# A change to a kernel

A Trainium2 kernel in raw Bass. Each change is traced through the code before it is run; then its result is given, and at the end why.

## The inputs

From the reference program:

~~~python
D_MODEL = 1024
BATCH = 1
SEQ = 512
DEPTH = 2
N_MIXERS = 2
SSM_GROUP = 16
SSM_GROUPS = D_MODEL // SSM_GROUP
SSM_STATE = 64
CONV_WIDTH = 3
FFN_HIDDEN = ((8 * D_MODEL + 3 * 256 - 1) // (3 * 256)) * 256
N_SSM_LAYERS = (DEPTH + 1) // 2
N_CONV_LAYERS = DEPTH // 2
RMS_EPS = 1e-6
DT_MIN = 1e-3
DT_MAX = 1e-1
N_ATTN_LAYERS = (DEPTH + 1) // 2
N_HGRN_LAYERS = DEPTH // 2
ATTN_HEAD_DIM = 64
ATTN_HEADS = D_MODEL // ATTN_HEAD_DIM
DILATED_PATTERNS = ((128, 1), (512, 4), (2048, 16))
N_GROUPS = len(DILATED_PATTERNS)
ROPE_THETA = 10000.0
HGRN_EXPAND = 128
HGRN_HEADS = D_MODEL // HGRN_EXPAND
HGRN_DK = HGRN_EXPAND
HGRN_DV = D_MODEL // HGRN_HEADS
HGRN_CHUNK = 64
D_FF = 4 * D_MODEL
LN_EPS = 1e-5
DEEPNORM_ALPHA = (2 * DEPTH) ** 0.25
DEEPNORM_BETA = (8 * DEPTH) ** -0.25
F32 = jnp.float32
_drawn_inputs = setup_inputs
def setup_inputs(seed=0):
    out = dict(first_inputs(seed))
    for name, value in second_inputs(seed + 1).items():
        if name != "x":
            out[name + "_2"] = value
    return out
def setup_inputs(seed=0):
    import zlib
    import numpy as np
    out = dict(_drawn_inputs(seed))
    spreads = {}
    factors = {'norm1_g': 4.498,
     'norm2_g': 6.319,
     'b_ada': 2.91,
     'ssm_a_re': 64.0,
     'ssm_a_im': 47.384,
     'ssm_log_step': 55.64,
     'ssm_b_re': 64.0,
     'ssm_b_im': 64.0,
     'ssm_c_re': 64.0,
     'ssm_c_im': 64.0,
     'final_g': 2.819,
     'hgrn_norm_g_2': 24.077,
     'lb_logits_2': 8.0}
    for name, (base, spread) in spreads.items():
        noise = np.random.default_rng([zlib.crc32(name.encode()), seed]).standard_normal(out[name].shape)
        drawn = base * np.exp(spread * noise) if base else spread * noise
        out[name] = __import__('jax').numpy.asarray(drawn.astype(out[name].dtype))
    for name, factor in factors.items():
        out[name] = (out[name] * factor).astype(out[name].dtype)
    return out
~~~

## The kernel

This version passes the check below. Parts that the changes do not touch are left out, as marked.

~~~python
import itertools
import math
from contextlib import ExitStack
import numpy as np
from concourse import mybir
from concourse.alu_op_type import AluOpType as ALU
F32 = mybir.dt.float32
F32R = mybir.dt.float32r
BF16 = mybir.dt.bfloat16
I32 = mybir.dt.int32
ACT = mybir.ActivationFunctionType
AX = mybir.AxisListType
P = 128
D = 1024
T = 512
KT = D // P
HALF = 4 * 512
# ... lines 18 to 20 left out
CL = 8
NC_S5 = T // CL
ALPHA = 4 ** 0.25
# ... lines 24 to 30 stand in the diff
P_FFN_A = P_SSM + 4
P_CONV = P_FFN_A + 17
P_CONVO = P_CONV + 8
P_FFN_B = P_CONVO + 2
P_ATTN = P_FFN_B + 17
P_ATTNO = P_ATTN + 24
P_FFN_C = P_ATTNO + 2
P_HGRN = P_FFN_C + 16
P_HGRNO = P_HGRN + 10
P_FFN_D = P_HGRNO + 2
N_PAIRS = P_FFN_D + 16
def hgrn_parts(un):
    p = P_HGRN
# ... lines 44 to 54 left out
def half(h):
    return slice(h * H2, (h + 1) * H2)
def first_halved(n):
    return 6 if n == 1 else 4
def tiles_done(n, k, h):
    f = first_halved(n)
    before = 0 if n == 1 else 10 + 12 * (n - 2)
    return before + (k + 1 if k < f else f + h * (KT - f) + k - f + 1)
# ... lines 63 to 66 left out
    before = 0 if n == 1 else 7 + 9 * (n - 2)
# ... lines 68 to 70 left out
def normed_done(n, k, h):
    return 16 * (n - 1) + 8 * h + k + 1
def norm_bank(n, h):
    return 4 * ((LAST[n] + 1 + h) % 2)
def half_width(p):
    if P_CONV <= p < P_CONVO:
        return (4 * 384, 4 * 384)
    if P_ATTN <= p < P_ATTNO:
        return (4 * 384, 4 * 384)
    if P_HGRN <= p < P_HGRNO:
        return (2048, 2048) if p in (P_HGRN, P_HGRNO - 1) else (1024, 1024)
    if p in (P_FFN_A + 15, P_FFN_A + 16, P_FFN_B + 15, P_FFN_B + 16):
        return (2048, 1024)
    return (2048, 2048)
def build(nc, xT, xU, cT, cC, adap, adaw, bada, norms, s5a, s5bc, s5d, wstream, convw, lnp, hgn, lbl,
          rot, masks, hmask, consts, jsel, gsel, out):
    with ExitStack() as ctx:
        masks = masks.bitcast(BF16)
        def sem(name):
            return ctx.enter_context(nc.semaphore(name))
# ... lines 91 to 114 stand in the diff
        Ft = sb("Ft", [P, 2, 2, 4, 8, 16], c=s5)
        etmp = sb("etmp", [P, 2, 8, 4, 16], c=s5)
        ftmp = sb("ftmp", [P, 2, 4, 8, 16], c=s5)
        nC = sb("nC", [P, 2, 32, 16], c=s5)
        Bb = sb("Bb", [P, 2, 2, 64], c=s5)
        pad = sb("pad", [P, 384], c=s5)
        AB_U = sb("AB_U", [P, 8, 16], c=s5)
        S5A = sb("S5A", [P, 3, 32], c=s5)
        BM = sb("BM", [P, 2, 64], c=s5)
        prmi = sb("prmi", [P, 32], I32, c=s5)
        XU = sb("XU", [P, 64, NC_S5], c=s5)
        BC = sb("BC", [P, 4, 32, 16], c=s5)
        RHO = sb("RHO", [P, 32, NC_S5], c=s5)
        CS = sb("CS", [P, 2, 32, NC_S5], c=s5)
        bada_s = sb("bada_s", [P, 48], c=s5)
        cs = sb("cs", [P, KT], c=s5)
        csb = sb("csb", [P, KT, 32], c=s5)
        arow = sb("arow", [P, T], c=s5)
        PH = sb("PH", [P, 7, 32], c=s5)
        SH = sb("SH", [P, 7, 32], c=s5)
        ct = sb("ct", [P, 2 * T], c=s5)
        GS = sb("GS", [P, P + 8], c=s5)
        ABg = sb("ABg", [P, 8, 16], c=s5)
        JS = sb("JS", [1, 8, P], c=s5)
        prm = sb("prm", [P, 24, 32], c=s5)
        AP_ = sb("AP_", [P, 2, 9, 32], c=s5)
        QP = sb("QP", [P, 2, 8, 32], c=s5)
        AB_f = sb("AB_f", [P, 2, KT], c=s5)
        FT = sb("FT", [P, 2, 4, P], c=s5)
        Kf = sb("Kf", [P, 8, 64], c=s5)
        u_s = sb("u_s", [P, 2, T], c=s5)
        U_s = sb("U_s", [P, 2, 8, NC_S5], c=s5)
        rt = sb("rt", [P, 2, 4 * NC_S5], c=s5)
        Xin = sb("Xin", [P, 2, 4, NC_S5 + 1], c=s5)
        Yi = sb("Yi", [P, 8, 4, 16], c=s5)
# ... lines 150 to 155 stand in the diff
        Wl = sb("Wl", [P, 2, 2 * HALF], F32R, c=ws)
        ws.close()
        WhA, WlA, QKb = [], [], []
        for w, name in ((WhA, "WhA"), (WlA, "WlA")):
            for s in range(2):
                w.append(sb(name + str(s), [P, 8 * 384], F32R))
                QKb.append(sb(name + "_QK" + str(s), [P, 2, T]))
        tmp = sb("tmp", [P, 4, T])
        nv = sb("nv", [P, 3, T])
        mu = sb("mu", [P, T])
        SQA = nv[:, 1, :]
        at = ExitStack()
# ... lines 168 to 173 left out
        swp = (mu, Rn)
        Pr = (nv[:, 0, :], nv[:, 1, :])
        PT = (nv[:, 2, :], sq[:, 0, :])
        V0T = sq[:, 1, :]
# ... lines 178 to 183 left out
        Hq = (HQ, sq[:, 1, :])
# ... lines 185 to 194 left out
        Hr = (Rn, HS1)
# ... lines 196 to 200 left out
        CVb = sb("CVb", [P, 2 + T], c=cv)
        adab = sb("adab", [P, 2, HALF], c=cv)
# ... lines 203 to 208 stand in the diff
        ada_pe, rho_done = sem("ada_pe"), sem("rho_done")
        x_in = sem("x_in")
        xu_in = sem("xu_in")
        late_in = sem("late_in")
        raw_in = [sem("raw_in0"), sem("raw_in1")]
        ada2_in = [sem("ada2_in0"), sem("ada2_in1")]
        ada2_used, c2_in, c2_act = sem("ada2_used"), sem("c2_in"), sem("c2_act")
        split_h = sem("split_h")
        split_l = sem("split_l")
        acc_ready = sem("acc_ready")
        free_act = sem("free_act")
        free_dve = sem("free_dve")
        out_done = sem("out_done")
        v_ord = sem("v_ord")
        a_ord = sem("a_ord")
        nm_x = sem("nm_x")
# ... lines 225 to 233 left out
        nm_l = sem("nm_l")
# ... lines 235 to 254 left out
        hid_l = sem("hid_l")
        at_s = {n: sem("at_" + n) for n in (
            "swap",
            "qf",
            "swf",
            "qk",
            "v0t",
# ... lines 262 to 280 left out
        def w_high(p, h, n):
            return w_part(Wh, WhA, p, h, n)
        def w_low(p, h, n):
            return w_part(Wl, WlA, p, h, n)
# ... lines 285 to 327 left out
        HID = {"A": 0, "CV": 22, "B": 30, "C": 52, "D": 84}
        @block.sync
        def _(sp):
            sp.dma_start(S5A[:, :, :], s5a).then_inc(s5a_in, 16)
            sp.dma_start(cs[:, :], cC).then_inc(c_in, 16)
            sp.dma_start(X[:, :, :], xT).then_inc(x_in, 16)
            sp.dma_start(cst[:, 0:3 * P], consts[:, :]).then_inc(cst_in, 16)
            for a in range(2):
                sp.dma_start(raw[:, a, :], adap[a]).then_inc(raw_in[a], 16)
            sp.dma_start(BC[:, :, :, :], s5bc).then_inc(bc_in, 16)
            for i in range(4):
                sp.dma_start(ada_land[i][:, :], adap[2 + i]).then_inc(land_in[i], 16)
            for dst, src in ((BM[:, :, :], hmask[:, 4 * P + T:].rearrange("p (x n) -> p x n", x=2)), (NRM[:, :, :], norms), (bada_s[:, :], bada[:, 0:48]),
                             (S5D[:, :], s5d), (GS[:, :], gsel), (JS[:, :, :], jsel)):
                sp.dma_start(dst, src).then_inc(consts_in, 16)
            for a in range(6, N_ADA_PE):
                sp.wait_ge(ada_pe, a - 5)
                sp.dma_start(raw[:, a % 2, :], adap[a]).then_inc(raw_in[a % 2], 16)
            sp.dma_start(XU[:, :, :], xU).then_inc(xu_in, 16)
            for dst, src in ((LNP[:, :, :], lnp), (CW[:, :, :], convw), (HG[:, :], hgn), (LB[:, 0:2, :], lbl)):
                sp.dma_start(dst, src).then_inc(late_in, 16)
            def load(p, widths):
                for h in range(2):
                    if isinstance(p, int) and p == 0:
                        sp.wait_ge(ada_pe, N_ADA_PE - 1 + h)
                    else:
                        sp.wait_ge(split_l, 2 * p - 1 + h)
                    sp.dma_start(raw[:, h, 0:widths[h]], wstream[p][:, h * HALF:h * HALF + widths[h]]).then_inc(raw_in[h], 16)
            def load_run(first, end):
                with sp.Fori(0, end - first) as i:
                    load(first + i, half_width(first))
            def load_swiglu(first):
                load_run(first, first + 15)
                load(first + 15, half_width(first + 15))
                load(first + 16, half_width(first + 16))
            load(0, half_width(0))
            load_run(1, P_FFN_A)
            load_swiglu(P_FFN_A)
            load_run(P_CONV, P_CONVO)
            load_run(P_CONVO, P_FFN_B)
# ... lines 368 to 389 stand in the diff
            def norm_sums(n, h):
                ln, b, c = LN_INDEX.get(n), norm_bank(n, h), half(h)
                pe.wait_ge(nm_x, tiles_done(n, 7, h))
                pe.wait_ge(nm_sa, square_adds_done(n, 6, h))
                mm(PS[:, b, c], ones_d, SQA[:, c], start=True, stop=False)
                if ln is not None:
                    pe.wait_ge(nm_xs, 2 * ln + h + 1)
                    mm(PS[:, b + 1, c], ones_d, nv[:, 0, c], start=True, stop=False)
                    mm(PS[:, b + 1, c], ones_d, X[:, KT - 1, c], start=False, stop=True).then_inc(nm_mean, 1)
                pe.wait_ge(nm_sq, squares_done(n, 7, h))
                mm(PS[:, b, c], ones_d, sq[:, 1, c], start=False, stop=True).then_inc(nm_mm, 1)
            pe.wait_ge(cst_in, 16)
            for k in range(KT):
                pe.wait_ge(nm_sq, k + 1)
                mm(PS[:, 7, :], ones_d, sq[:, k % 2, :], start=k == 0, stop=k == KT - 1).then_inc(nm_mm, 1)
            pe.wait_ge(s5_s["cact"], 1)
            for k in range(N_ADA_PE):
                if 2 <= k < 6:
                    pe.wait_ge(land_in[k - 2], 16)
                    w = ada_land[k - 2][:, :]
                else:
                    pe.wait_ge(raw_in[k % 2], 16 if k < 2 else 32)
# ... lines 412 to 504 left out
            def wait_pair(p):
                pe.wait_ge(split_l, 2 * p + 2)
# ... lines 507 to 509 left out
            def product(p, s, kt, nt, xh, xl, by_k=False, ready=None, lead=4):
                wait_pair(p)
                w = nt * P
                def one(k, m):
# ... lines 514 to 520 left out
                    if k == kt - 1:
                        last.then_inc(acc_ready, 1 if m < nt - 1 else 5 - nt)
# ... lines 523 to 590 left out
            def last_product(p, n, kt):
                wait_pair(p)
                s = p % 2
                for h in range(2):
                    c = half(h)
                    for i, m in enumerate((0, 2, 1, 3) if n == 1 else range(4)):
# ... lines 597 to 602 left out
                        if i % 2:
                            last.then_inc(acc_ready if h else acc_half, 2 if h else 1)
# ... lines 605 to 648 left out
            def attn_tile(un, i):
                p, m = P_ATTN + 3 * un + i // 3, i % 3
                if m == 0:
                    pe.wait_ge(split_l, 2 * p + 2)
# ... lines 653 to 655 left out
                last.then_inc(acc_ready, 2 if m == 2 and i < 6 else 1)
            def attn_values(un, i):
# ... lines 658 to 667 left out
                last.then_inc(acc_ready, 2 if i == 7 else 1)
# ... lines 669 to 683 left out
            def scores(un, r):
                if r == 0:
                    pe.wait_ge(at_s["qk"], 6 * (un + 1))
                    if un == 0:
                        pe.wait_ge(late_in, 16 * 6)
                        pe.wait_ge(free_act, P_ATTN)
                        pe.wait_ge(free_dve, P_ATTN)
# ... lines 691 to 727 left out
            for un in range(8):
                if un == 0:
# ... lines 730 to 736 stand in the diff
                                last = attn_k_half(m, k, h)
                                if h == 1 and k == KT - 1:
                                    last.then_inc(acc_ready, 2 if m == 2 else 1)
# ... lines 740 to 752 left out
            p = P_ATTNO
            filler = iter([(m, k) for m in range(4) for k in range(KT - 1)])
            def out_part(m, k):
                c0 = (k // 4) * HALF + (k % 4) * 512 + m * P
# ... lines 757 to 775 left out
            for m in range(4):
                out_part(m, KT - 1).then_inc(acc_ready, 1)
            last_product(P_ATTNO + 1, 5, KT)
            sq_relu(P_FFN_C, 5, "C")
            def hg_tile(part, m, bank, ks, inc=0):
# ... lines 781 to 788 left out
                if inc:
                    last.then_inc(acc_ready, inc)
            def hg_values(part, r, bank, inc=0):
# ... lines 792 to 800 left out
                if inc:
                    last.then_inc(acc_ready, inc)
# ... lines 803 to 839 left out
            def hg_mean(un, h):
                pe.wait_ge(hg_s["sq"], 2 * un + h + 1)
                mm(PS[:, HO[un][h] + 1, :], ones_h, sq[:, h, :], start=True, stop=True).then_inc(hg_s["ms"], 1)
            def hg_core(un, fill):
# ... lines 844 to 851 left out
                hg_out(un, 1)
                hg_mean(un, 0)
# ... lines 854 to 860 stand in the diff
                hg_values(hgrn_parts(0)[2], r, 6, 4 if r == 3 else 0)
            def unit_fill(un):
                fp, qp, vp = hgrn_parts(un)
                def fill(i):
                    if i == 0:
                        pe.wait_ge(split_l, 2 * vp[0] + 2)
# ... lines 867 to 869 left out
                    elif i == 4:
                        pe.wait_ge(split_l, 2 * fp[0] + 2)
                        pe.wait_ge(hg_s["st"], 2 * un)
                        hg_tile(fp, 0, 0, range(4))
                    else:
                        hg_tile(fp, 0, 0, range(4, KT), 1)
                        hg_tile(fp, 1, 1, range(KT), 3)
                        pe.wait_ge(split_l, 2 * qp[0] + 2)
# ... lines 878 to 882 left out
            def last_fill(i):
                fp, qp, vp = hgrn_parts(3)
                if i == 0:
                    pe.wait_ge(split_l, 2 * fp[0] + 2)
# ... lines 887 to 889 left out
                elif i == 4:
                    pe.wait_ge(split_l, 2 * qp[0] + 2)
# ... lines 892 to 905 left out
            def out_fill(i):
                if i == 0:
                    pe.wait_ge(split_l, 2 * P_HGRNO + 2)
# ... lines 909 to 918 left out
            for k in (6, 7):
                pe.wait_ge(hg_s["gl"], k + 1)
                for m in range(4):
                    last = hg_out_part(m, k)
                    if k == 7:
                        last.then_inc(acc_ready, 1)
# ... lines 925 to 928 left out
        def _(act):
            o = Order(act, a_ord)
            A = nc.scalar.activation
            def squares(n, ks, h=None):
                c = slice(0, T) if h is None else half(h)
                for k in ks:
                    if n:
                        act.wait_ge(nm_x, tiles_done(n, k, h))
# ... lines 937 to 942 left out
                    A(SQA if n and k == 0 else sq[:, k % 2, c], X[:, k, c], ACT.Square).then_inc(nm_sq, 1)
            def rsqrt_estimate(n, h):
                c = half(h)
                act.wait_ge(nm_v, 1 + halves_done(n, h))
                o.link(A(nv[:, 1, c], nv[:, 2, c], ACT.Ln))
                A(Rn[:, c], nv[:, 1, c], ACT.Exp, scale=-0.5).then_inc(nm_r0, 1)
            def split(p, widths):
                s = p % 2
                for h in range(2):
                    act.wait_ge(raw_in[h], 16 * (2 + p + 1))
# ... lines 953 to 958 stand in the diff
            def normed(n, h, ks, shift):
                c = half(h)
                for k in ks:
                    act.wait_ge(nm_t, normed_done(n, k, h))
                    if shift is None:
                        nc.scalar.copy(class_half(Hh[:, k, :], h), X[:, k, c].rearrange("p (n r) -> p n r", r=4)).then_inc(nm_h, 1)
                        continue
                    t = tmp[:, k % 4, c]
                    if n < 8:
                        A(Hh[:, k, c], t, ACT.Identity, bias=shift(k)).then_inc(nm_h, 1)
                    if n in LN_INDEX:
                        A(X[:, k, c], t, ACT.Identity, bias=shift(k)).then_inc(nm_xb if n < 8 else nm_l, 1)
            def norm(n, shift=None):
# ... lines 972 to 976 left out
                rsqrt_estimate(n, 0)
                normed(n, 0, (0, 1), shift)
# ... lines 979 to 986 stand in the diff
            act.wait_ge(c_in, 16)
            A(csb[:, :, :], cs[:, :].rearrange("p (k o) -> p k o", o=1).broadcast_to([P, KT, 32]), ACT.Silu).then_inc(s5_s["cact"], 1)
# ... lines 989 to 1003 left out
            nc.scalar.copy(RHO[:, :, 1:], prm[:, 12, :].rearrange("p (i o) -> p i o", o=1).broadcast_to([P, 32, NC_S5 - 1])).then_inc(rho_done, 1)
            act.wait_ge(s5_s["rn"], 1)
            nc.scalar.copy(PS[:, 2, :], Rn[:, :]).then_inc(s5_s["rnp"], 1)
            act.wait_ge(ada_pe, N_ADA_PE)
            nc.scalar.copy(arow[:, :], PS[:, 3, :]).then_inc(s5_s["row"], 1)
            def s5_ft(t):
                if t:
                    act.wait_ge(s5_s["inc"], t)
                for c in range(2):
                    act.wait_ge(s5_s["tr"], 2 * t + c + 1)
                    nc.scalar.copy(FT[:, c, :, :].rearrange("p i s -> p (i s)"), PS[:, 1, :]).then_inc(s5_s["ftc"], 1)
                if t >= 2:
                    act.wait_ge(s5_s["kx"], t - 1)
                nc.scalar.copy(Bb[:, t % 2].rearrange("p c (i h) -> p c i h", i=4), Ft[:, t % 2, :, :, 0, :]).then_inc(s5_s["bb"], 1)
# ... lines 1018 to 1029 left out
            for t in range(KT):
# ... lines 1031 to 1043 left out
                nc.scalar.copy(Gh[:, t, :], PS[:, 7, :]).then_inc(s5_s["gh"], 1)
# ... lines 1045 to 1047 left out
            for j in range(4):
# ... lines 1049 to 1055 left out
                for m in range(2):
                    if j:
                        act.wait_ge(hid_f, 2 * (j - 1) + m + 1)
                    if j < 3:
                        act.wait_ge(acc_ready, 4 * p + 3 + m)
                        A(tmp[:, m, :], PS[:, 4 * (p % 2) + 2 + m, :], ACT.Sigmoid).then_inc(hid_t, 1)
                    else:
                        act.wait_ge(acc_half, m + 1)
                        A(tmp[:, m, half(0)], half_tile(p, 0, 2 * m + 1), ACT.Sigmoid).then_inc(hid_t, 1)
# ... lines 1065 to 1067 left out
            def gate_half1(m):
                p = P_SSM + 3
                act.wait_ge(acc_ready, 4 * p + 2 * m + 2)
                A(tmp[:, m, half(1)], half_tile(p, 1, 2 * m + 1), ACT.Sigmoid).then_inc(hid_t, 1)
# ... lines 1072 to 1093 left out
            def up_pair(p, func, g0, nt):
                ahead(p)
                for m in range(nt):
                    t = hc[1] + m
                    act.wait_ge(acc_ready, 4 * p + m + 1)
                    if t >= 4:
                        act.wait_ge(hid_l, t - 3)
# ... lines 1101 to 1103 left out
                for m in range(nt):
                    t = hc[1] + m
                    act.wait_ge(hid_f, 10 + t + 1)
                    nc.scalar.copy(Gh[:, g0 + m, :], tmp[:, t % 4, :]).then_inc(hid_h, 1)
# ... lines 1108 to 1124 left out
            A(LB[:, 2, :], LB[:, 2, :], ACT.Sigmoid).then_inc(lb_done, 1)
            for j in range(8):
# ... lines 1127 to 1129 left out
                act.wait_ge(acc_ready, 4 * p + 2)
                act.wait_ge(hid_l, t)
# ... lines 1132 to 1135 left out
                nc.scalar.copy(Gh[:, j, :], tmp[:, 3, :]).then_inc(hid_h, 1)
# ... lines 1137 to 1142 left out
            def attn_swap(un, i):
                n = 6 * un + i
                act.wait_ge(acc_ready, 4 * (P_ATTN + 3 * un + i // 3) + i % 3 + 1)
# ... lines 1146 to 1155 left out
            def attn_pt(un, r):
                for h in range(2):
# ... lines 1158 to 1160 left out
                    nc.scalar.copy(PT[h][:, :], PS[:, 4 + h, :]).then_inc(at_s["ptc"], 1)
            def attn_v0t(un):
                act.wait_ge(acc_ready, 4 * (P_ATTN + 3 * un + 2) + 1)
                if un:
                    act.wait_ge(at_s["v0x"], 2 * un)
                for f in range(2):
                    nc.scalar.copy(by_block(V0T, f), by_class2(PS[:, attn_bank(un, 6), :], f)).then_inc(at_s["v0t"], 1)
            def attn_v12(un, i):
                act.wait_ge(acc_ready, 4 * (P_ATTN + 3 * un + 2) + i - 4)
                if un:
                    act.wait_ge(at_s["o"], 4 * un)
                nc.scalar.copy(V12[:, 2 * i - 14:2 * i - 12, :].rearrange("p r e -> p (r e)"), PS[:, attn_bank(un, i), :]).then_inc(at_s["v"], 1)
            def attn_v0(un):
# ... lines 1174 to 1187 stand in the diff
                    if i == 0:
                        if un:
                            attn_v12(un - 1, 8)
# ... lines 1191 to 1197 left out
                        attn_v12(un, 7)
                    if un and i % 2 == 0 and i < 8:
# ... lines 1200 to 1206 stand in the diff
            act.wait_ge(at_s["v0"], 16)
            act.sem_inc(free_act, 2)
            attn_exp(7, 0)
            attn_pt(7, 0)
            ahead(P_ATTNO)
# ... lines 1212 to 1217 left out
            down_pair(P_ATTNO + 1)
            norm(5, lambda k: LNP[:, 1, k:k + 1])
# ... lines 1220 to 1227 left out
            sq_relu(P_FFN_C)
            norm(6, lambda k: LNP[:, 3, k:k + 1])
            def hg_gates(un):
                fp, qp, vp = (x[0] for x in hgrn_parts(un))
                if un:
                    act.wait_ge(hg_s["gl"], 2 * un)
                for h in range(2):
# ... lines 1235 to 1240 stand in the diff
                    A(Hf[h][:, :], Hf[h][:, :], ACT.Ln).then_inc(hg_s["ln"], 1)
                for h in range(2):
                    g = 2 * un + h
                    act.wait_ge(hg_s["b"], g + 1)
                    A(Heb[h][:, :], Hb[h][:, :], ACT.Exp).then_inc(hg_s["ex"], 1)
                    act.wait_ge(hg_s["k1"], g + 1)
# ... lines 1247 to 1258 stand in the diff
            def hg_copy_values(un):
                pv = hgrn_parts(un)[2][0]
                bank = 4 if un else 6
                act.wait_ge(acc_ready, 4 * (pv + 1))
                if un:
                    act.wait_ge(hg_s["o"], 2 * un)
                nc.scalar.copy(HV[:, :, :], PS[:, bank:bank + 2, :].rearrange("p b (r e) -> p (b r) e", r=2)).then_inc(hg_s["v"], 1)
            def hg_core(un, p2, p3):
                for h in range(2):
# ... lines 1268 to 1270 left out
                    nc.scalar.copy(HkT[h][:, :], PS[:, HB[un][h] + 1, :]).then_inc(hg_s["ktc"], 1)
                split_next(p2)
                for h in range(2):
                    g = 2 * un + h
                    act.wait_ge(hg_s["o"], g + 1)
                    A(sq[:, h, :], PS[:, HO[un][h], :], ACT.Square).then_inc(hg_s["sq"], 1)
                    nc.scalar.copy(Hkd[h][:, :], PS[:, HO[un][h], :]).then_inc(hg_s["oc"], 1)
# ... lines 1278 to 1282 left out
                for h in range(2):
# ... lines 1284 to 1288 left out
                    nc.scalar.copy(Gh[:, g, :], Hon[:, :]).then_inc(hg_s["gh"], 1)
# ... lines 1290 to 1297 left out
            act.sem_inc(free_act, P_HGRNO - P_HGRN)
            hg_core(3, P_HGRNO + 1, None)
            act.sem_inc(free_act, 1)
            down_pair(P_HGRNO + 1)
            norm(7, lambda k: LNP[:, 5, k:k + 1])
            sq_relu(P_FFN_D)
            norm(8, lambda k: LNP[:, 7, k:k + 1])
        @block.vector
        def _(dve):
# ... lines 1307 to 1310 left out
            def low(p, widths):
                s = p % 2
                for h in range(2):
# ... lines 1314 to 1319 stand in the diff
            def newton(r, v, a, b):
                link(TT(a, r, r, ALU.mult))
# ... lines 1322 to 1427 left out
            STT(Rn[:, :], yv[:, :], 1.5, PS[:, 5, :], ALU.add, ALU.mult).then_inc(s5_s["rn"], 1)
            dve.wait_ge(s5_s["rn"], 1)
            def s5_u(t):
                if t >= 2:
                    dve.wait_ge(s5_s["fir"], t - 1)
                STT(u_s[:, t % 2, :], X[:, t, :], AB_f[:, 0, t:t + 1], PS[:, 2, :], ALU.mult, ALU.mult).then_inc(s5_s["xr"], 1)
# ... lines 1434 to 1438 left out
            def s5_kf(t):
# ... lines 1440 to 1443 left out
                STT(Kf[:, 0, :], BM[:, 1, :], S5D[:, t:t + 1], Kf[:, 0, :], ALU.mult, ALU.add).then_inc(s5_s["kf"], 1)
# ... lines 1445 to 1482 left out
            def s5_low(t):
                dve.wait_ge(s5_s["gh"], t + 1)
                TT(Gl[:, t, :], PS[:, 7, :], Gh[:, t, :].bitcast(F32), ALU.subtract).then_inc(s5_s["gl"], 1)
# ... lines 1486 to 1527 left out
            def ada2(a):
                dve.wait_ge(ada2_in[a % 2], 16 * (a // 2 + 1))
                for m in range(2):
                    w = adab[:, a % 2, m * D:(m + 1) * D]
                    x = 2 * ADA2[a] + m
                    ins = STT(w, w, 1.0, c_act2[:, :], ALU.mult, ALU.mult, accum_out=MODS[:, x:x + 1])
                    if m:
                        ins.then_inc(ada2_used, 1)
                    else:
                        step(ins)
            def add_square(n, k, h=0):
                f = first_halved(n)
                c = slice(0, T) if k < f else half(h)
                dve.wait_ge(nm_sq, squares_done(n, k, h))
                if k > 1:
                    dve.wait_ge(nm_sa, square_adds_done(n, k - 1, h))
                TT(SQA[:, c], SQA[:, c], sq[:, k % 2, c], ALU.add).then_inc(nm_sa, 1)
            for j in range(4):
                p = P_SSM + j
                ahead(p)
# ... lines 1548 to 1556 stand in the diff
                    link(STT(AM[:, 1, :], MODS[:, 32:40], 1.0, NRM[:, 1, :], ALU.add, ALU.mult))
                    dve.sem_inc(s5_s["mods"], 1)
                if j == 1:
                    add_square(1, 1)
                elif j:
                    add_square(1, 2 * j - 2)
                    add_square(1, 2 * j - 1)
                if j == 3:
                    break
                for m in range(2):
# ... lines 1567 to 1569 left out
                    STT(tmp[:, 2 + m, :], v, MODS[:, 16 + t:17 + t], tmp[:, m, :], ALU.mult, ALU.mult).then_inc(hid_f, 1)
                    dve.wait_ge(hid_f, t + 1)
                    TT(X[:, t, :], X[:, t, :], tmp[:, 2 + m, :], ALU.add).then_inc(nm_x, 1)
                dve.sem_inc(free_dve, 1)
            def gated_tile(m, h):
                p, t, c = P_SSM + 3, 6 + m, half(h)
                dve.wait_ge(hid_t, 6 + 2 * h + m + 1)
                STT(tmp[:, 2 + m, c], half_tile(p, h, 2 * m), MODS[:, 16 + t:17 + t], tmp[:, m, c], ALU.mult, ALU.mult).then_inc(hid_f, 1)
                dve.wait_ge(hid_f, 6 + 2 * h + m + 1)
                TT(X[:, t, c], X[:, t, c], tmp[:, 2 + m, c], ALU.add).then_inc(nm_x, 1)
# ... lines 1580 to 1605 left out
            def scaled(n, k, h):
# ... lines 1607 to 1609 left out
                if n in LN_INDEX:
                    if k >= AHEAD:
                        if n == 8 and k >= 4:
                            dve.wait_ge(nm_l, normed_done(8, k - 4, h))
                        link(TT(t, X[:, k, c], mu[:, c], ALU.subtract))
                    STT(t, t, gain(k), Rn[:, c], ALU.mult, ALU.mult).then_inc(nm_t, 1)
                elif bias is None:
                    STT(X[:, k, c], X[:, k, c], gain(k), Rn[:, c], ALU.mult, ALU.mult).then_inc(nm_t, 1)
                else:
                    STT(t, X[:, k, c], gain(k), Rn[:, c], ALU.mult, ALU.mult).then_inc(nm_t, 1)
            def lowp(n, k, h):
# ... lines 1621 to 1625 left out
                dve.wait_ge(nm_h, normed_done(n, k, h))
                if bias is None:
                    TT(class_half(Hl[:, k, :], h), X[:, k, c].rearrange("p (n r) -> p n r", r=4), class_half(hh, h), ALU.subtract).then_inc(nm_l, 1)
                else:
                    STT(Hl[:, k, c], tmp[:, k % 4, c], bias(k), hh[:, c], ALU.add, ALU.subtract).then_inc(nm_l, 1)
            def normed(n, h, ks):
                for k in ks:
                    if k == 0:
                        scaled(n, 0, h)
                    if k + 1 < KT:
                        scaled(n, k + 1, h)
                    lowp(n, k, h)
            for m in range(2):
                gated_tile(m, 0)
            add_square(1, 6, 0)
            rstd(1, 0)
            normed(1, 0, (0, 1))
            gated_tile(0, 1)
            normed(1, 0, (2, 3))
            gated_tile(1, 1)
            add_square(1, 6, 1)
            dve.wait_ge(nm_x, tiles_done(1, 7, 1))
            dve.sem_inc(free_dve, 1)
            normed(1, 0, range(4, KT))
            rstd(1, 1)
            normed(1, 1, range(KT))
            def last_down(p, n, add):
# ... lines 1653 to 1660 stand in the diff
                        dve.wait_ge(acc_half, 2 * (n - 1) + k // 2 - 1)
                    add(k, PS[:, 4 * (p % 2) + 2 * h + k // 2 - 2, :].rearrange("p (m n) -> p m n", m=2), c)
                    if ln is not None:
                        for x in (k, k + 1) if k == 4 else (k,):
                            dve.wait_ge(nm_x, tiles_done(n, x, h))
                            sync()
                            ins = TT(nv[:, 0, c], nv[:, 0, c], X[:, x, c], ALU.add)
                            if x < KT - 2:
# ... lines 1669 to 1674 stand in the diff
                tiles(4, 0)
                tiles(6, 0)
                rstd(n, 0)
                normed(n, 0, (0, 1))
                tiles(4, 1)
                normed(n, 0, (2, 3))
                tiles(6, 1)
# ... lines 1682 to 1689 stand in the diff
                TT(Gl[:, g, :], tmp[:, t % 4, :], Gh[:, g, :].bitcast(F32), ALU.subtract).then_inc(hid_l, 1)
            def up_swiglu(p, g0):
                ahead(p)
                for m in range(2):
                    t = hc[1] + m
                    dve.wait_ge(hid_t, hc[0] + m + 1)
                    dve.wait_ge(acc_ready, 4 * p + 3 + m)
# ... lines 1697 to 1703 left out
            def down(p, m0, add, final=None, ln=False, fetch=True):
                if fetch:
                    ahead(p)
                for m in range(4):
                    dve.wait_ge(acc_ready, 4 * p + m + 1)
# ... lines 1709 to 1712 left out
                    ins.then_inc(nm_x, 1)
                    k = m0 + m
                    if ln and k:
                        dve.wait_ge(nm_x, tiles_done(final, k, 0))
# ... lines 1717 to 1720 left out
                else:
                    dve.wait_ge(nm_x, tiles_done(final, m0 + 3, 0))
# ... lines 1723 to 1725 left out
            def swiglu(p0, g2, n):
                p = p0
                for tiles in DFF_CHUNKS0:
                    for j in range(tiles // 2):
# ... lines 1730 to 1733 left out
                        if p == P_FFN_A + 1:
                            dve.wait_ge(ada2_used, 16)
                            link(TT(MODS[:, 40:48], MODS[:, 40:48], bada2[:, 24:32], ALU.add))
                        p += 1
                    for d in range(2):
                        if tiles == DFF_CHUNKS0[2] and d == 1:
                            if n == 2:
                                dve.wait_ge(ada2_used, len(ADA2))
# ... lines 1742 to 1752 left out
            def gated2(g2):
                def add(k, ps, c):
                    for m in range(2):
                        STT(X[:, k + m, c], ps[:, m, :], MODS[:, g2 + k + m:g2 + k + m + 1], X[:, k + m, c], ALU.mult, ALU.add).then_inc(nm_x, 1)
# ... lines 1757 to 1765 left out
            def deepnorm2(first, n_xb=0):
                def add(k, ps, c):
# ... lines 1768 to 1770 left out
                    if first:
                        STT(x, x, ALPHA, ps, ALU.mult, ALU.add).then_inc(nm_x, 2)
                    else:
                        TT(x, x, ps, ALU.add).then_inc(nm_x, 2)
# ... lines 1775 to 1795 left out
            dve.wait_ge(late_in, 16 * 4)
            TT(LB[:, 2, :], LB[:, 1, :], LB[:, 0, :], ALU.subtract).then_inc(lb_diff, 1)
            link(V_.memset(CVb[:, 0:2], 0.0))
            for j in range(8):
# ... lines 1800 to 1804 left out
                dve.wait_ge(acc_ready, 4 * p + 4)
# ... lines 1806 to 1813 left out
                TT(Gl[:, j, :], tmp[:, 3, :], Gh[:, j, :].bitcast(F32), ALU.subtract).then_inc(hid_l, 1)
# ... lines 1815 to 1819 left out
            dve.wait_ge(late_in, 16 * 6)
# ... lines 1821 to 1850 left out
            def attn_out(un):
                dve.wait_ge(at_s["o"], 4 * un + 4)
                src = PS[:, 6, :].rearrange("p (r n) -> p r n", r=4)
# ... lines 1854 to 1863 stand in the diff
                    if un and i % 2 == 0 and i < 8:
                        attn_max(un - 1, i // 2)
                    if 1 <= i < 7:
                        attn_rot(un, i - 1)
                    if un and i % 2 == 0 and i < 8:
# ... lines 1869 to 1875 stand in the diff
                attn_max(7, r)
                attn_weights(7, r)
                if r == 0:
                    ahead(P_ATTNO)
# ... lines 1880 to 1882 left out
            down(P_ATTNO, 0, deepnorm(True), 5, True, False)
            last_down(P_ATTNO + 1, 5, deepnorm2(True))
            sq_relu(P_FFN_C, 6)
            dve.wait_ge(late_in, 16 * 8)
            dve.wait_ge(lb_done, 1)
            def hg_gates(un):
                for h in range(2):
                    g = 2 * un + h
                    lb, oml = LB[:, 2, g:g + 1], LB[:, 3, g:g + 1]
                    dve.wait_ge(hg_s["sf"], 4 * un + 2 * h + 1)
# ... lines 1893 to 1898 stand in the diff
                    V_.tensor_tensor_scan(Hb[h][:, :], RST[:, :], Hf[h][:, :], 0.0, ALU.mult, ALU.add).then_inc(hg_s["b"], 1)
                    dve.wait_ge(hg_s["b"], g + 1)
                    bb = Hb[h][:, :].rearrange("p (c i) -> p c i", i=64)
                    TT(Hf[h][:, :].rearrange("p (c i) -> p c i", i=64), bb[:, :, 63:64].broadcast_to([P, 8, 64]), bb, ALU.subtract).then_inc(hg_s["bd"], 1)
                for h in range(2):
                    g = 2 * un + h
                    dve.wait_ge(hg_s["k1"], g + 1)
                    dve.wait_ge(hg_s["ex"], 3 * g + 3)
# ... lines 1907 to 1920 stand in the diff
            def hg_states(un, h):
                g = 2 * un + h
# ... lines 1923 to 1938 left out
            def hg_normed(un, h):
# ... lines 1940 to 1944 left out
                STT(Hon[:, :], Hkd[h][:, :], HG[:, g:g + 1], Hr[h][:, :], ALU.mult, ALU.mult).then_inc(hg_s["on"], 1)
            def hg_low(un, h):
                g = 2 * un + h
                dve.wait_ge(hg_s["gh"], g + 1)
                TT(Gl[:, g, :], Hon[:, :], Gh[:, g, :].bitcast(F32), ALU.subtract).then_inc(hg_s["gl"], 1)
# ... lines 1950 to 1973 left out
            dve.sem_inc(free_dve, P_HGRNO - P_HGRN)
# ... lines 1975 to 1979 left out
        def _(pool):
# ... lines 1981 to 1988 left out
            def s5_f(t):
# ... lines 1990 to 1997 left out
                TTg(Ft[:, b, 0], ftmp[:, 0], ftmp[:, 1], ALU.subtract).then_inc(s5_s["f"], 1)
# ... lines 1999 to 2026 left out
            for a in range(len(ADA2)):
                if a >= 2:
                    pool.wait_ge(ada2_used, a - 1)
                pool.dma_start(adab[:, a % 2, :], adaw[ADA2[a] - N_ADA_PE]).then_inc(ada2_in[a % 2], 16)
# ... lines 2031 to 2089 left out
    for un in range(8):
# ... lines 2091 to 2105 left out
    for un in range(1, 3):
# ... lines 2107 to 2170 left out
~~~

## The check

Each version is built for the chip and then run in the instruction-level simulator with its race detector on. The run must end, and the outputs must be finite and agree with the reference within bounds. A version can fail by a data race, a semaphore race, a deadlock, NaN or inf, wrong values, a read of memory that it has not written, or a refusal by the build. The simulator fills memory that was never written with NaN and refuses most reads of bytes that still belong to an earlier tile.

## Change 1, to the kernel above

~~~diff
--- before.py
+++ after.py
@@ -24,7 +24,8 @@
 RMS_EPS, LN_EPS = 1e-6, 1e-5
 N_ADA = 24
 N_ADA_PE = 8
-ADA2 = [a for j in range(4) for a in (8 + j, 12 + 2 * j, 13 + 2 * j)] + list(range(20, 2 * N_ADA))
+ADA2 = [8, 12, 13, 9, 14, 15, 10, 11, 16, 17, 18, 19] + list(range(20, 2 * N_ADA))
+ADA2_END = (3, 7, 10, 12)
 NEG = -1.0e30
 KEY0 = (0, 0, 32, 64)
 P_SSM = 0
@@ -91,24 +92,19 @@
         def sb(name, shape, dt=F32, c=ctx):
             return c.enter_context(nc.sbuf_tensor(name, shape, dt))
         X = sb("X", [P, KT, T])
+        cst = sb("cst", [P, 3 * P + 4])
+        ident, ones_d, ones_h = cst[:, 0:P], cst[:, P:2 * P], cst[:, 2 * P:3 * P]
+        NRM = sb("NRM", [P, 5, KT])
+        sq = sb("sq", [P, 2, T])
+        Rn = sb("Rn", [P, T])
         land = ExitStack()
         ada_land = [sb("ada_land" + str(i), [P, HALF], c=land) for i in range(4)]
         land.close()
         Gh = sb("Gh", [P, KT, T], F32R)
+        LB = sb("LB", [P, 4, KT])
         Gl = sb("Gl", [P, KT, T], F32R)
         raw = sb("raw", [P, 2, HALF])
-        cst = sb("cst", [P, 3 * P + 4])
-        ident, ones_d, ones_h = cst[:, 0:P], cst[:, P:2 * P], cst[:, 2 * P:3 * P]
-        MODS = sb("MODS", [P, 96])
-        NRM = sb("NRM", [P, 5, KT])
-        AM = sb("AM", [P, 4, KT])
-        LNP = sb("LNP", [P, 8, KT])
-        CW = sb("CW", [P, 3, KT])
         HG = sb("HG", [P, KT])
-        LB = sb("LB", [P, 4, KT])
-        S5D = sb("S5D", [P, KT])
-        sq = sb("sq", [P, 2, T])
-        Rn = sb("Rn", [P, T])
         PS = ctx.enter_context(nc.psum_tensor("PS", [P, 8, 512], F32))
         s5 = ExitStack()
         Et = sb("Et", [P, 2, 2, 8, 4, 16], c=s5)
@@ -150,6 +146,7 @@
         yv = sb("yv", [P, T], c=s5)
         s5.close()
         Hh = sb("Hh", [P, KT, T], F32R)
+        S5D = sb("S5D", [P, KT])
         Hl = sb("Hl", [P, KT, T], F32R)
         ws = ExitStack()
         Wh = sb("Wh", [P, 2, 2 * HALF], F32R, c=ws)
@@ -203,6 +200,10 @@
         c_act2 = sb("c_act2", [P, D], c=cv)
         bada2 = sb("bada2", [P, 80], c=cv)
         cv.close()
+        MODS = sb("MODS", [P, 96])
+        LNP = sb("LNP", [P, 8, KT])
+        AM = sb("AM", [P, 4, KT])
+        CW = sb("CW", [P, 3, KT])
         consts_in = sem("consts_in")
         s5a_in, bc_in, c_in, cst_in = sem("s5a_in"), sem("bc_in"), sem("c_in"), sem("cst_in")
         land_in = [sem("land_in" + str(i)) for i in range(4)]
@@ -368,22 +369,24 @@
             load_swiglu(P_FFN_B)
             load(P_ATTN, half_width(P_ATTN))
             load(P_ATTN + 1, half_width(P_ATTN + 1))
-            sp.wait_ge(nm_x, tiles_done(4, 7, 1))
+            sp.wait_ge(hid_l, HID["C"])
             for dst, src in ((ROT[:, :, :], rot[:, :, :]), (MK[:, :, :], masks[:, :, :])):
                 sp.dma_start(dst, src).then_inc(late_in, 16)
             load_run(P_ATTN + 2, P_ATTNO)
-            load_run(P_ATTNO, P_HGRN)
-            load(P_HGRN, half_width(P_HGRN))
-            load(P_HGRN + 1, half_width(P_HGRN + 1))
-            sp.wait_ge(nm_x, tiles_done(6, 7, 1))
+            load_run(P_ATTNO, P_FFN_C + 2)
+            sp.wait_ge(nm_x, tiles_done(5, 7, 1))
             for dst, src in ((HM[:, :, :], hmask[:, 0:4 * P].rearrange("p (r k) -> p r k", r=4)), (RST[:, :], hmask[:, 4 * P:4 * P + T])):
                 sp.dma_start(dst, src).then_inc(late_in, 16)
-            load_run(P_HGRN + 2, P_HGRNO - 1)
+            load_run(P_FFN_C + 2, P_HGRN)
+            load(P_HGRN, half_width(P_HGRN))
+            load_run(P_HGRN + 1, P_HGRNO - 1)
             load_run(P_HGRNO - 1, N_PAIRS)
-            for h in range(2):
-                sp.wait_ge(nm_l, normed_done(8, 7, h))
-                sp.dma_start(out[:, :, half(h)], X[:, :, half(h)]).then_inc(out_done, 16)
-            sp.wait_ge(out_done, 32)
+            sp.wait_ge(nm_l, normed_done(8, 7, 0))
+            sp.dma_start(out[:, :, half(0)], X[:, :, half(0)]).then_inc(out_done, 16)
+            for k in range(0, KT, 2):
+                sp.wait_ge(nm_l, normed_done(8, k + 1, 1))
+                sp.dma_start(out[:, k:k + 2, half(1)], X[:, k:k + 2, half(1)]).then_inc(out_done, 16)
+            sp.wait_ge(out_done, 16 * 5)
         @block.tensor
         def _(pe):
             mm = nc.tensor.matmul
@@ -730,7 +733,7 @@
                     wait_pair(P_ATTN)
                     for h in range(2):
                         for k in range(KT):
-                            if h == 0 and k == 3:
+                            if h == 0 and k == 4:
                                 norm_sums(4, 1)
                             pe.wait_ge(nm_l, normed_done(4, k, h))
                             for m in range(3):
@@ -854,7 +857,6 @@
                 fill(4)
                 hg_mean(un, 1)
                 fill(5)
-            pe.wait_ge(late_in, 16 * 8)
             first_product(P_HGRN, 4, 6, 6)
             wait_pair(P_HGRN + 1)
             for r in range(4):
@@ -953,6 +955,14 @@
                     if h == 0 and p >= 2:
                         act.wait_ge(acc_ready, 4 * (p - 1))
                     nc.scalar.copy(w_high(p, h, widths[h]), raw[:, h, 0:widths[h]]).then_inc(split_h, 1)
+            def split_half(p, h):
+                act.wait_ge(raw_in[h], 16 * (2 + p + 1))
+                if h == 0:
+                    act.wait_ge(acc_ready, 4 * (p - 1))
+                if p == P_ATTNO:
+                    act.wait_ge(at_s["s"], 28)
+                w = half_width(p)[h]
+                nc.scalar.copy(w_high(p, h, w), raw[:, h, 0:w]).then_inc(split_h, 1)
             def ahead(p):
                 if p + 1 < N_PAIRS:
                     split(p + 1, half_width(p + 1))
@@ -979,8 +989,13 @@
                 squares(n, (4, 5), 1)
                 normed(n, 0, (2, 3), shift)
                 squares(n, (6, 7), 1)
-                normed(n, 0, range(4, KT), shift)
+                normed(n, 0, (4, 5), shift)
+                if n == 4:
+                    split_half(P_ATTN + 1, 0)
+                normed(n, 0, (6, 7), shift)
                 rsqrt_estimate(n, 1)
+                if n == 4:
+                    split_half(P_ATTN + 1, 1)
                 normed(n, 1, range(KT), shift)
                 if n in LN_INDEX and n < 8:
                     act.wait_ge(nm_xb, 16 * (LN_INDEX[n] + 1))
@@ -1174,14 +1189,6 @@
                 for i, lo, hi in ((9, 0, 4), (10, 4, 6)):
                     act.wait_ge(at_s["v0x"], 2 * un + i - 8)
                     nc.scalar.copy(V0[:, lo:hi, :].rearrange("p j e -> p (j e)"), PS[:, attn_bank(un, i), 0:(hi - lo) * P]).then_inc(at_s["v0"], 1)
-            def split_half(p, h):
-                act.wait_ge(raw_in[h], 16 * (2 + p + 1))
-                if h == 0:
-                    act.wait_ge(acc_ready, 4 * (p - 1))
-                if p == P_ATTNO:
-                    act.wait_ge(at_s["s"], 28)
-                w = half_width(p)[h]
-                nc.scalar.copy(w_high(p, h, w), raw[:, h, 0:w]).then_inc(split_h, 1)
             for un in range(8):
                 p = P_ATTN + 3 * un
                 for i in range(9):
@@ -1200,7 +1207,7 @@
                         attn_exp(un - 1, i // 2)
                     if un and i % 2 == 1:
                         attn_pt(un - 1, i // 2)
-                    if i % 3 < 2:
+                    if i % 3 < 2 and (un or i > 1):
                         split_half(p + i // 3 + 1, i % 3)
             attn_v12(7, 8)
             attn_v0(7)
@@ -1235,6 +1242,8 @@
                     act.wait_ge(acc_ready, 4 * fp + 1 + h)
                     A(Hf[h][:, :], PS[:, h, :], ACT.Sigmoid).then_inc(hg_s["sf"], 1)
                     A(Hemb[h][:, :], PS[:, h, :], ACT.Sigmoid, scale=-1.0).then_inc(hg_s["sf"], 1)
+                if 0 < un < 3:
+                    split_next(P_HGRN + 3 * un + 2)
                 nc.scalar.preload_act_table_set("natural_log_exp_and_others")
                 for h in range(2):
                     act.wait_ge(hg_s["f"], 2 * un + h + 1)
@@ -1247,12 +1256,12 @@
                     A(Hemb[h][:, :], Hb[h][:, :], ACT.Exp, scale=-1.0).then_inc(hg_s["ex"], 1)
                     act.wait_ge(hg_s["bd"], g + 1)
                     A(Hf[h][:, :], Hf[h][:, :], ACT.Exp).then_inc(hg_s["ex"], 1)
-                if un < 3:
-                    split_next(P_HGRN + 3 * un + 2)
                 act.wait_ge(hg_s["ex"], 6 * un + 6)
                 for h in range(2):
                     act.wait_ge(acc_ready, 4 * qp + HG_Q_ACC[un] + 1 + h)
                     A(Hb[h][:, :], PS[:, 2 + h, :], ACT.Sigmoid).then_inc(hg_s["sg"], 1)
+                if un == 0:
+                    split_next(P_HGRN + 2)
             def split_next(p):
                 for h in range(2):
                     split_half(p, h)
@@ -1314,6 +1323,10 @@
                     dve.wait_ge(split_h, 2 * p + h + 1)
                     w = w_high(p, h, widths[h]).bitcast(F32)
                     TT(w_low(p, h, widths[h]), raw[:, h, 0:widths[h]], w, ALU.subtract).then_inc(split_l, 1)
+            def low_half(p, h):
+                dve.wait_ge(split_h, 2 * p + h + 1)
+                w = half_width(p)[h]
+                TT(w_low(p, h, w), raw[:, h, 0:w], w_high(p, h, w).bitcast(F32), ALU.subtract).then_inc(split_l, 1)
             def ahead(p):
                 if p + 1 < N_PAIRS:
                     low(p + 1, half_width(p + 1))
@@ -1548,9 +1561,9 @@
                 if j == 0:
                     dve.wait_ge(late_in, 16 * 4)
                     dve.wait_ge(c2_act, 1)
-                for i in range(3):
-                    ada2(3 * j + i)
-                dve.wait_ge(ada2_used, 3 * j + 3)
+                for a in range(ADA2_END[j - 1] if j else 0, ADA2_END[j]):
+                    ada2(a)
+                dve.wait_ge(ada2_used, ADA2_END[j])
                 link(TT(MODS[:, 16 + 2 * j:18 + 2 * j], MODS[:, 16 + 2 * j:18 + 2 * j], bada2[:, 2 * j:2 * j + 2], ALU.add))
                 if j == 3:
                     link(TT(MODS[:, 24:40], MODS[:, 24:40], bada2[:, 8:24], ALU.add))
@@ -1653,8 +1666,12 @@
                 ln = LN_INDEX.get(n)
                 def tiles(k, h):
                     c = half(h)
-                    for x in (k - 2, k - 1) if k == 6 else range(1, 4) if h == 0 else ():
-                        add_square(n, x, h)
+                    if k == 6 and h == 1:
+                        add_square(n, 4, 1)
+                        add_square(n, 5, 1)
+                    if k == 4 and h == 0:
+                        for x in range(1, 4):
+                            add_square(n, x)
                     if h:
                         dve.wait_ge(acc_ready, 4 * p + k - 2)
                     else:
@@ -1669,6 +1686,9 @@
                                 step(ins)
                             else:
                                 ins.then_inc(nm_xs, 1)
+                    if k == 4 and h == 0:
+                        add_square(n, 4, 0)
+                        add_square(n, 5, 0)
                     if k == 6:
                         add_square(n, 6, h)
                 ahead(p)
@@ -1682,8 +1702,13 @@
                 dve.wait_ge(nm_x, tiles_done(n, 7, 1))
                 dve.sem_inc(free_dve, 1)
                 normed(n, 0, range(4, KT))
+                if n == 4:
+                    low_half(P_ATTN + 1, 0)
                 rstd(n, 1)
-                normed(n, 1, range(KT))
+                normed(n, 1, range(4))
+                if n == 4:
+                    low_half(P_ATTN + 1, 1)
+                normed(n, 1, range(4, KT))
             hc = [10, 0]
             def hidden_out(t, g):
                 dve.wait_ge(hid_h, t + 1)
@@ -1854,10 +1879,6 @@
                 hi = Gh[:, un, :].rearrange("p (n r) -> p r n", r=4)
                 link(V_.tensor_copy(hi, src))
                 TT(Gl[:, un, :].rearrange("p (n r) -> p r n", r=4), src, hi.bitcast(F32), ALU.subtract).then_inc(at_s["otl"], 1)
-            def low_half(p, h):
-                dve.wait_ge(split_h, 2 * p + h + 1)
-                w = half_width(p)[h]
-                TT(w_low(p, h, w), raw[:, h, 0:w], w_high(p, h, w).bitcast(F32), ALU.subtract).then_inc(split_l, 1)
             for un in range(8):
                 p = P_ATTN + 3 * un
                 for i in range(9):
@@ -1869,7 +1890,7 @@
                         attn_weights(un - 1, i // 2)
                     if un and i == 8:
                         attn_out(un - 1)
-                    if i % 3 < 2:
+                    if i % 3 < 2 and (un or i > 1):
                         low_half(p + i // 3 + 1, i % 3)
                 dve.sem_inc(free_dve, 3 if un < 7 else 2)
             for r in range(4):
@@ -1893,6 +1914,8 @@
                     TS(Hf[h][:, :], Hf[h][:, :], oml, lb, ALU.mult, ALU.add).then_inc(hg_s["f"], 1)
                     dve.wait_ge(hg_s["sf"], 4 * un + 2 * h + 2)
                     TS(Hkd[h][:, :], Hemb[h][:, :], oml, None, ALU.mult).then_inc(hg_s["k1"], 1)
+                if 0 < un < 3:
+                    low_next(P_HGRN + 3 * un + 2)
                 for h in range(2):
                     g = 2 * un + h
                     dve.wait_ge(hg_s["ln"], g + 1)
@@ -1907,14 +1930,14 @@
                     TT(Hke[h][:, :], Hkd[h][:, :], Hf[h][:, :], ALU.mult).then_inc(hg_s["ke"], 1)
                     dve.wait_ge(hg_s["ke"], g + 1)
                     TT(Hkd[h][:, :], Hkd[h][:, :], Hemb[h][:, :], ALU.mult).then_inc(hg_s["kd"], 1)
-                if un < 3:
-                    low_next(P_HGRN + 3 * un + 2)
                 for h in range(2):
                     g = 2 * un + h
                     dve.wait_ge(hg_s["sg"], g + 1)
                     link(TT(Hq[h][:, :], PS[:, 2 + h, :], Hb[h][:, :], ALU.mult))
                     TT(Hq[h][:, :], Hq[h][:, :], Heb[h][:, :], ALU.mult).then_inc(hg_s["qd"], 1)
                 dve.wait_ge(hg_s["kd"], 2 * un + 2)
+                if un == 0:
+                    low_next(P_HGRN + 2)
             def low_next(p):
                 for h in range(2):
                     low_half(p, h)
~~~

### Trace

**Step 1, the diff in order.**
- `ADA2` is reordered and `ADA2_END` is new.
- Allocations: `cst`, `NRM`, `sq`, `Rn` move ahead of `land`. `LB` moves between `Gh` and `Gl`, and `S5D` between `Hh` and `Hl`. `MODS`, `LNP`, `AM`, `CW` move behind `cv.close()`.
- SP: the ROT/MK gate becomes `hid_l`, the HM/RST gate becomes norm 5's `nm_x`. The `load_run` calls are re-cut and the output is stored in five DMAs.
- PE: `norm_sums(4, 1)` goes from k=3 to k=4, and `late_in` 128 is dropped ahead of HGRN.
- ACT and DVE: `split_half`/`low_half` of `P_ATTN + 1` move into norm 4, HGRN splits move, and `add_square` calls move.

**Step 2, ADA2.** The entries are 8,12,13 | 9,14,15,10 | 11,16,17 | 18,19 with ends 3,7,10,12. A chunk a fills MODS columns 2a and 2a+1. Trip j=0 needs columns 16,17 (chunk 8). j=1 needs 18,19 (chunk 9). j=2 needs 20,21 (chunk 10, index 6). j=3 needs 22,23 (chunk 11, index 7) and 24:40 (chunks 12 to 19, all within 12 entries). The DMA parity and `16 * (a // 2 + 1)` follow the index, so they still match. `swiglu`'s wait for 16 still covers chunks 20 to 23. The arithmetic closes.

**Step 3, `LB` address.** Which bytes does `LB` now hold? `ada_land` is four tensors of HALF=2048 fp32, 8192 B each, 32768 B in all. `land.close()` frees them and the next allocation is `Gh`, 8*512*4 = 16384 B. Before the change `Gh` and `Gl` covered those 32768 B exactly, while `LB` lay beyond `raw`. Now `Gh` covers `ada_land[0]` and `[1]`, and `LB` (4*8*4 = 128 B) starts at offset 16384. That is the first 128 B of `ada_land[2]`.

**Step 4, who touches those bytes.** SP issues `sp.dma_start(ada_land[i][:, :], adap[2 + i])`; i=2 carries chunk 4. PE reads it at k=4 after `land_in[2]`. SP later issues `(LB[:, 0:2, :], lbl)` into its first 64 B. The waits between are `sp.wait_ge(ada_pe, a - 5)` for a=6 and 7, thus 1 and 2. The XU load and the LNP, CW, HG loads add no wait. `ada_pe` at 2 covers chunks 0 and 1 only; chunk 4 needs 5. SP never waits on `land_in[2]` either. The Trainium skill's DMA page says two DMAs through the same engine are not ordered, and only the completion semaphore orders them. So the LB write is unordered both with the landing DMA and with the matmul read of k=4. This is reached on every schedule.

**Step 5, `S5D`.** From the `s5` base, `Et` takes 2*2*8*4*16*4 = 8192 B and `Ft` 2*2*4*8*16*4 = 8192 B; `etmp` starts at 16384. `s5.close()` returns that base to `Hh`, 16384 B, so `S5D` (32 B) is the first 32 B of `etmp`. SP fills `S5D` at the start with `consts_in`. `s5_kf(t)` reads `S5D[:, t:t + 1]` for t=0..7, while `etmp` is the scratch of the same phase by its `c=s5` and its place beside `Et`. Its writers are in left-out lines. A write of `etmp` during that phase would destroy the diagonal coefficients or race with their load. The address overlap itself follows from printed sizes.

**Step 6, does the shift matter further?** `Et` to `prmi` add up to 8192+8192+4096+4096+4096+1024+1536+512+384+512+128 = 32768 B, the size of `Hh` plus `Hl`. `XU` starts right there. With `S5D` between them, `Hl` now ends 32 B into `XU`. The exact fit that the `pad` tensor kept is lost; whether a stray order still covers those bytes depends on omitted waits.

**Step 7, `MODS`, `LNP`, `AM`, `CW`.** They take 384+256+128+96 = 864 B from wherever `cv` began. `CVb` is 514*4 = 2056 B, and lines ahead of it are left out, so the exact partner is not certain. It is some tensor of `cv` if that stack starts at `CVb`; then `V_.memset(CVb[:, 0:2], 0.0)` and the conv writes fall on MODS, LNP, AM and CW, although `norm(5)` to `norm(8)` still read LNP. A second danger, later in time than step 4.

**Step 8, split order.** The norm-4 calls issue `split_half(P_ATTN + 1, 0)` and `(…, 1)` once, and `(un or i > 1)` skips exactly i=0,1 of un=0. DVE does the same with `low_half`. `split_h` and `split_l` therefore keep their totals. The `acc_ready` wait for `4 * P_ATTN` is met by the last FFN_B pair, whose sums the norm already needs. No cycle appears in the printed lines.

**Step 9, square adds and PE norm sums.** `add_square(n, 4, 0)` and `(n, 5, 0)` now follow the tile adds of k=4, whose X increments ACT's squares need, so the order is feasible. `add_square(n, 4, 1)`, `(n, 5, 1)` stay ahead of tiles(6, 1). The order in SQA is still chained through `nm_sa`. PE's `norm_sums(4, 1)` at k=4 needs normed half 0 up to k=3, and DVE reaches tiles(6, 1) after those four. This closes.

**Step 10, output and late loads.** One store plus four gives 5*16 = 80, the awaited count; X slices are disjoint. The removed PE wait on `late_in` 128 leaves DVE's wait of the same value ahead of its HGRN gates. The early ROT/MK write meets the overlaid regions after hidden tiles of FFN_B; its exact neighbours are omitted.

**Step 11, weighing.** The schedule edits check out where visible. The allocation moves do not: `LB` on live `ada_land[2]` comes with complete printed evidence and very early, in the first loads. `S5D` on `etmp` is of the same kind, and the MODS group is less certain. The race detector should meet an unordered access pair before any value is compared, so a data race is the forecast; wrong values would be the next result.

Verdict before the run: it fails with a data race (chance of passing: 8 in 100).

### Result

The version failed with a data race.

~~~text
RaceCondition: Single-core race (core 0)
WRITE(LB) without proper synchronization with prior op WRITE(ada_land2) that updates land_in2 to 16, but this WRITE only waited on land_in2 >= 0. Both are SDMA packets (numbered per (queue, engine) ring, over the whole run, in the order their producers registered them): prior is packets on HWDGE queue of SP (qSPDynamicHW) engines 0,1,2,3,4,5,6,7,8,9,10,11,12,13,14,15 (#9 on engine 0); current is packets on HWDGE queue of SP (qSPDynamicHW) engines 0,1,2,3,4,5,6,7,8,9,10,11,12,13,14,15 (#23 on engine 0): same ring (engine 0), but no packet from #9 up to (not including) #23 carries DMB or WB, and [cut]
Prior Instruction I-61 :  SP DMACopy out=[dt.float32@ada_land2_set:[[2048, 128], [1, 2048]]] in=[dt.float32@adap_set+1048576:[[2048, 128], [1, 2048]]] queue=qSPDynamicHW mode=Copy oob_is_err=True cce_op=AluOpType.bypass single_packet=False ant_dge_precooked=True  update:S[land_in2]+=16
Current Instruction I-77 :  SP DMACopy out=[dt.float32@LB_set:[[32, 128], [1, 16]]] in=[dt.float32@lbl_set:[[16, 128], [1, 16]]] queue=qSPDynamicHW mode=Copy oob_is_err=True cce_op=AluOpType.bypass single_packet=False ant_dge_precooked=True  update:S[late_in]+=16
~~~

## Trying a fix

Steps 3 and 4 found it: prior I-61 writes `ada_land2`, current I-77 writes `LB`, and the wait on `land_in2` is 0, not 16. Restoring separate bytes cures it. The same slip puts `S5D` on `etmp` (step 5) and `MODS`, `LNP`, `AM`, `CW` on `cv` space, likely live.

~~~diff
--- before.py
+++ after.py
@@ -102,8 +102,13 @@
         land.close()
         Gh = sb("Gh", [P, KT, T], F32R)
-        LB = sb("LB", [P, 4, KT])
         Gl = sb("Gl", [P, KT, T], F32R)
         raw = sb("raw", [P, 2, HALF])
+        MODS = sb("MODS", [P, 96])
+        AM = sb("AM", [P, 4, KT])
+        LNP = sb("LNP", [P, 8, KT])
+        CW = sb("CW", [P, 3, KT])
         HG = sb("HG", [P, KT])
+        LB = sb("LB", [P, 4, KT])
+        S5D = sb("S5D", [P, KT])
         PS = ctx.enter_context(nc.psum_tensor("PS", [P, 8, 512], F32))
         s5 = ExitStack()
@@ -147,5 +152,4 @@
         s5.close()
         Hh = sb("Hh", [P, KT, T], F32R)
-        S5D = sb("S5D", [P, KT])
         Hl = sb("Hl", [P, KT, T], F32R)
         ws = ExitStack()
@@ -201,8 +205,4 @@
         bada2 = sb("bada2", [P, 80], c=cv)
         cv.close()
-        MODS = sb("MODS", [P, 96])
-        LNP = sb("LNP", [P, 8, KT])
-        AM = sb("AM", [P, 4, KT])
-        CW = sb("CW", [P, 3, KT])
         consts_in = sem("consts_in")
         s5a_in, bc_in, c_in, cst_in = sem("s5a_in"), sem("bc_in"), sem("c_in"), sem("cst_in")
~~~

`Gh` and `Gl` again cover exactly the 32768 B of `ada_land`, and `LB` lies behind `raw`. The `s5` base and the space total return to those of the passing version, so `Hh` and `Hl` fit 32768 B again. No count changes. The remaining risk is a second fault in the moved splits, square adds or the earlier ROT/MK and HM/RST loads, whose overlays stand partly in left-out lines. Chance of passing: 77 in 100.

The patched version passed the check.

The pass confirms that the patched version meets the check, and no more; it was not run on a chip. Restoring `LB` to bytes of its own cures the reported overlap. The hunks for `S5D` and for the `MODS` group were not tested alone, and the latter rests on left-out lines, as its "likely" says. The new places of `LB`, `S5D`, `MODS`, `LNP`, `AM` and `CW` are given up; the moves of `cst`, `NRM`, `sq` and `Rn` and the schedule edits stay.

## Why change 1 failed

The deciding rule is the Trainium skill's, on its DMA page: a shared queue or engine does not order the write of a later DMA after the write of an earlier one; waiting for the earlier DMA's completion semaphore does. Before the change, `LB` stood beyond `raw`, so its load needed no such wait. A chip is exposed too: the landing data could overwrite `LB`, or `LB` could overwrite chunk 4 before PE reads it (not run).

The trace in hindsight. Steps 3 and 4 decided the forecast, and both hold: the address of `LB` and the missing wait.

The matmul read in step 4 is not in the message. Step 5's address holds, but the writers of `etmp` are in left-out lines. Step 7 said itself that the start of `cv` is uncertain. Step 6 left the omitted waits open, and step 10 its neighbours. The failing run settles none of these.

The patched version removes the overlaps that steps 5 and 7 suspected along with that of `LB`, so its pass does not show whether either would have failed by itself. It keeps the schedule edits of steps 8 to 10, which passed in that layout.

To carry over. When a persistent tensor is moved in among allocations that reuse a closed stack's space, add up the byte offsets to find which released tensor it now covers. Then check that its first write is ordered, directly or through other waits, after the completion of that tensor's own DMA and after its last reader, since a shared DMA queue does not order the two writes.
